# A change to a kernel

A Trainium2 kernel in raw Bass. Each change is traced through the code before it is run; then its result is given, and at the end why.

## The inputs

From the reference program:

~~~python
D_MODEL = 1024
BATCH = 1
SEQ = 2048
DEPTH = 1
DEC_BATCH = 1
DEC_SEQ = 32
PAST_LEN = 256
CHUNK = 64
N_META = 16
META_PAD = (-N_META) % CHUNK
HEAD_DIM = 64
A_HEADS = D_MODEL // 128
A_KV_HEADS = A_HEADS // 4
A_GROUP = A_HEADS // A_KV_HEADS
WINDOW = 128
WIN_CHUNKS = WINDOW // CHUNK
B_HEADS = D_MODEL // 256
SB_BLOCK = 128
C_HEADS = D_MODEL // 256
C_DK = HEAD_DIM
C_DV = HEAD_DIM
CONV_W = 4
GDN_CHUNK = 64
D_A = A_HEADS * HEAD_DIM
D_KV_A = A_KV_HEADS * HEAD_DIM
D_B = B_HEADS * HEAD_DIM
D_C = C_HEADS * C_DV
D_MIX = D_A + D_B + D_C
C_CONV = C_HEADS * (2 * C_DK + C_DV)
N_IN = D_A + 2 * D_KV_A + 3 * D_B + C_CONV + 2 * C_HEADS + D_MIX
RMS_EPS = 1e-6
NEG = -1e30
kernel_name = "hybrid_stream_swa_sb_gdn_step"
_drawn_inputs = setup_inputs
def setup_inputs(seed: int = 0) -> dict:
    key = jax.random.key(seed)
    ks = jax.random.split(key, 20)
    f32 = jnp.float32
    win_rows = min(WINDOW, PAST_LEN)
    nrm = lambda k, shape, scale: scale * jax.random.normal(k, shape, f32)
    dt = jnp.exp(jax.random.uniform(ks[15], (DEPTH, C_HEADS), f32, math.log(1e-3), math.log(1e-1)))
    return {
        'x_prompt': nrm(ks[0], (BATCH, SEQ, D_MODEL), 1.0),
        'x_sample': nrm(ks[1], (DEC_BATCH, DEC_SEQ, D_MODEL), 1.0),
        'cache_a_k': nrm(ks[2], (DEPTH, DEC_BATCH, win_rows, A_KV_HEADS, HEAD_DIM), 1.0),
        'cache_a_v': nrm(ks[3], (DEPTH, DEC_BATCH, win_rows, A_KV_HEADS, HEAD_DIM), 1.0),
        'cache_b_k': nrm(ks[4], (DEPTH, DEC_BATCH, PAST_LEN, B_HEADS, HEAD_DIM), 1.0),
        'cache_b_v': nrm(ks[5], (DEPTH, DEC_BATCH, PAST_LEN, B_HEADS, HEAD_DIM), 1.0),
        'state_c_conv': nrm(ks[6], (DEPTH, DEC_BATCH, CONV_W - 1, C_CONV), 1.0),
        'state_c_ssm': nrm(ks[7], (DEPTH, DEC_BATCH, C_HEADS, C_DK, C_DV), 0.1),
        'meta_tokens': nrm(ks[8], (N_META, D_MODEL), 1.0),
        'norm_pre': 1.0 + nrm(ks[9], (DEPTH, D_MODEL), 0.02),
        'norm_post': 1.0 + nrm(ks[10], (DEPTH, D_MODEL), 0.02),
        'w_in': nrm(ks[11], (DEPTH, D_MODEL, N_IN), D_MODEL ** -0.5),
        'w_out': nrm(ks[12], (DEPTH, D_MIX, D_MODEL), D_MIX ** -0.5),
        'sinks_a': nrm(ks[13], (DEPTH, A_HEADS), 0.5),
        'conv_c': nrm(ks[14], (DEPTH, CONV_W, C_CONV), CONV_W ** -0.5),
        'a_log_c': jnp.log(jax.random.uniform(ks[16], (DEPTH, C_HEADS), f32, 1.0, 16.0)),
        'dt_bias_c': dt + jnp.log(-jnp.expm1(-dt)),
        'onorm_c': 1.0 + nrm(ks[17], (DEPTH, C_DV), 0.02),
    }
def setup_inputs(seed=0):
    import zlib
    import numpy as np
    out = dict(_drawn_inputs(seed))
    spreads = {}
    factors = {}
    for name, (base, spread) in spreads.items():
        noise = np.random.default_rng([zlib.crc32(name.encode()), seed]).standard_normal(out[name].shape)
        drawn = base * np.exp(spread * noise) if base else spread * noise
        out[name] = __import__('jax').numpy.asarray(drawn.astype(out[name].dtype))
    for name, factor in factors.items():
        out[name] = (out[name] * factor).astype(out[name].dtype)
    return out
~~~

## The kernel

This version passes the check below. Parts that the changes do not touch are left out, as marked.

~~~python
from contextlib import ExitStack
import numpy as np
import concourse.bass as bass
from concourse import mybir
F32 = mybir.dt.float32
F32R = mybir.dt.float32r
BF16 = mybir.dt.bfloat16
ALU = mybir.AluOpType
ACT = mybir.ActivationFunctionType
AX = mybir.AxisListType
P = 128
D = 1024
KT = D // P
SEQ, NMETA, NSAMP, PAST, WIN = 2048, 16, 32, 256, 128
CH = 64
HD = 64
PAD = CH - NMETA
ROW0 = CH
SROW = ROW0 + SEQ
TILES = -(-(SROW + NSAMP) // P)
T = TILES * P
LAST = TILES - 1
SP0 = SROW - LAST * P
AH, AKV, BH, CHD = 8, 2, 4, 4
AG = AH // AKV
QA, KA, VA, QB, KB, VB, XC = 0, 512, 640, 768, 1024, 1280, 1536
AB, ZZ = 2304, 2312
VAW, VBW, ABW = 128, 256, 8
RV = VAW + VBW + ABW
SCALE = HD ** -0.5
NEG = -1e30
LN_EXP = "natural_log_exp_and_others"
BLOCKS = [(512 * b, min(512, T - 512 * b)) for b in range(-(-T // 512))]
NBLK = len(BLOCKS)
# ... lines 35 to 37 left out
CBLOCKS = [(CW * b, min(CW, T - CW * b)) for b in range(-(-T // CW))]
NB = len(CBLOCKS)
SBLOCKS = [(max(PAD, CW * b), min(CW * (b + 1), SROW + NSAMP) - max(PAD, CW * b)) for b in range(NB)]
RAWZ = KT
LEVELS = 6
C_ID, C_TRI, C_BLK, C_LO, C_HI = 0, 128, 256, 384, 512
C_CTRI, C_CID, C_LVL = 640, 640 + CH, 640 + 2 * CH
# ... lines 45 to 52 stand in the diff
    cf = np.zeros((P, NCF), np.float32)
    cf[:, C_ID:C_ID + P] = np.eye(P)
    cf[:, C_TRI:C_TRI + P] = same & (r[:, None] <= r[None, :])
    cf[:, C_BLK:C_BLK + P] = same
    cf[:, C_LO:C_LO + P] = (r < CH)[:, None]
    cf[:, C_HI:C_HI + P] = (r >= CH)[:, None]
    j, i = r[:, None] % CH, np.arange(CH)[None, :]
# ... lines 60 to 66 left out
    cb = np.zeros((P, NCB), np.float32)
    cb[:, M_ID:M_ID + P] = np.eye(P)
    cb[:, M_DT:M_DT + CH] = np.where(j <= i, 0, NEG)
    q, k = r[:, None], np.arange(2 * P)[None, :]
    win = np.where(q < CH, k < 3 * CH, k >= CH)
    cb[:, M_A:M_A + 2 * P] = np.where(win, 0, NEG)
# ... lines 73 to 79 stand in the diff
    with top:
        top.enter_context(nc.allow_non_contiguous_dma(reason="short vectors turned onto the partitions"))
        scope = [0]
        def fresh(name):
            scope[0] += 1
            return f"{name}_{scope[0]}"
        def sb(name, shape, dt=F32, st=top):
            return st.enter_context(nc.sbuf_tensor(fresh(name), shape, dt))
        def pb(name, shape, st):
            return st.enter_context(nc.psum_tensor(fresh(name), shape, F32))
        def sem(name, st):
            return nc.alloc_semaphore(name=fresh(name))
        cf = sb("cf", [P, NCF])
        cb = sb("cb", [P, NCB], BF16)
        base = sb("base", [P, KT // 2, T])
        base_flat = base[:, :, :].rearrange("p k t -> p (k t)")
# ... lines 96 to 101 stand in the diff
        eps = cf[:, C_EPS:C_EPS + 1]
        one = cf[:, C_ONE:C_ONE + 1]
        w_in = io["w_in"][0].rearrange("(k p) n -> p k n", p=P)
        def wide(ap, n, axis=1):
            a = ap.unsqueeze(axis)
            shape = list(a.shape)
            shape[axis] = n
            return a.to_broadcast(shape)
        def rows_and_conv(cx, acc, side, begun):
# ... lines 111 to 119 left out
            with ExitStack() as st:
# ... lines 121 to 152 left out
                (consts_in, taps_in, vectors_kept, vectors_turned, tails_turned, tails_copied, small_in, masks_in, cb_in, s0_in, zeroed, halo_zero, zero_ready, zero_out, w_high, w_low, sq_done, ln_done, rstd_done,
                 scaled, turned, kept, high, low, row_ready, row_kept, acc_ready, raw_kept, tapped, tap, halo_kept, copied, sample_tap, tail_kept,
                 conv_done, sig_done, silu_done, squared, ss_ready, ss_ln, rn_done, normed, gate_v, gate_s, sums, out_done) = (
                     sem(n, st) for n in names)
                x_in = [sem(f"x_in{i}", st) for i in range(2)]
                w_raw_in = [sem(f"w_raw_in{i}", st) for i in range(2)]
                split_out = [sem(f"split_out{i}", st) for i in range(2 * BT)]
                cv_out = [sem(f"cv_out{c}", st) for c in range(NC)]
# ... lines 161 to 183 left out
                with nc.Block() as block:
                    @block.sync
                    def _(sp):
# ... lines 187 to 215 left out
                        def store_conv(b, c):
                            c0, w = CBLOCKS[b]
# ... lines 218 to 448 left out
                    def _(dve):
                        def scale(n):
# ... lines 451 to 470 left out
                        def taps_of(u):
# ... lines 472 to 483 left out
                            if b == NB - 1:
                                at = SROW - CBLOCKS[b][0]
# ... lines 486 to 519 left out
                            dve.tensor_scalar(cx["beta"][:, :, :], cx["beta"][:, :, :], 1.0, None, ALU.add).then_inc(gate_v, 1)
# ... lines 521 to 575 left out
                    def _(pe):
                        def turn(n):
                            pe.wait_ge(scaled, n + 1)
                            for half in range(2):
                                if n:
                                    pe.wait_ge(kept, 2 * n - 1 + half)
                                for k in range(KT // 2):
                                    at = (half * KT // 2 + k) * P
# ... lines 584 to 651 left out
        class SideProjection:
            def __init__(self, st, acc, tiles, sizes):
# ... lines 654 to 661 left out
                loads, last_use, recent, first = [0, 0], {}, (NB - 2) % 2, 0
# ... lines 663 to 726 left out
            def load_rows(self, pool, done):
# ... lines 728 to 731 left out
                c0, width = SBLOCKS[self.order[self.step_end[step] - 1][1]]
# ... lines 733 to 735 left out
            def load(self, sp, t):
                if t >= len(self.tiles):
                    return
                at, segs = 0, self.tiles[t][0]
# ... lines 740 to 744 left out
            def store(self, sp, n):
                t, b, _ = self.order[n]
                c0, width = SBLOCKS[b]
# ... lines 748 to 758 left out
        def delta_net(cx, side, begun):
            with ExitStack() as st:
# ... lines 761 to 767 left out
                tg, dec, at, xt0, xc, rr, vn, oo, osq = (carve(4, CH) for _ in range(9))
# ... lines 769 to 811 left out
                with nc.Block() as block:
# ... lines 813 to 859 left out
                    def _(pe):
# ... lines 861 to 902 left out
                        def level_x(m, l):
                            pe.wait_ge(xh_kept, NL * m + l)
                            pe.wait_ge(y_kept, NL * m + l)
                            for a in range(2):
                                for c in range(2):
                                    for b in range(2):
                                        turned, y = xh[part(b), a, c], yh[part(b), c, a]
# ... lines 910 to 962 left out
                        for m in range(TILES + 1):
                            new, old = m < TILES, m > 0
# ... lines 965 to 1052 left out
                    def _(dve):
# ... lines 1054 to 1060 left out
                                dve.scalar_tensor_tensor(out=at[:, h, :], in0=b_kq[:, h % 2, h // 2, 1], scalar=cx["beta"][:, m, h:h + 1],
                                                         in1=dec[:, h, :], op0=ALU.mult, op1=ALU.mult).then_inc(at_ready, 1)
# ... lines 1063 to 1112 left out
                            dve.tensor_tensor(vn[half], b_vn[half, 0], cx["beta"][half, m, :].unsqueeze(2).to_broadcast([CH, 4, HD]),
                                              ALU.mult).then_inc(vn_kept, 1)
# ... lines 1115 to 1120 left out
                        def finish(m):
# ... lines 1122 to 1130 left out
                            dve.tensor_tensor(osq[:, :, :], oo[:, :, :], oo[:, :, :], ALU.mult).then_inc(o_squared, 1)
                            dve.wait_ge(o_squared, m + 1)
                            dve.tensor_reduce(oss[:, :], osq[:, :, :], AX.X, ALU.add).then_inc(o_rss, 1)
                        for m in range(TILES + 1):
                            new, old = m < TILES, m > 0
# ... lines 1136 to 1187 left out
        def window_attention():
            with ExitStack() as st:
                kc = sb("kc", [P, P], st=st)
                vc = sb("vc", [P, P], st=st)
# ... lines 1192 to 1199 left out
                b_pt = pb("b_pt", [P, 2, AG, P], st)
                b_o = pb("b_o", [P, 2, AG, P], st)
                names = ("cache_in sink_in turned kct_kept nsink_ready scores_ready max_ready bias_ready exp_done sink_biased sink_exp "
                         "den_ready recip_ready normed pt_ready pt_kept_act pt_kept_dve o_ready o_kept "
                         "swapped krow_turned krow_kept krow_out").split()
                (cache_in, sink_in, turned, kct_kept, nsink_ready, scores_ready, max_ready, bias_ready, exp_done, sink_biased, sink_exp,
# ... lines 1206 to 1211 stand in the diff
                units = [(m, s) for m in range(TILES + 1) for s in range(AG // 2)]
                slots = [(j, u) for u in range(2) for j in range(AKV)]
                N = len(units)
                def keys(m):
                    return P if m == 0 else (WIN + NSAMP if m == TILES else 2 * P)
                def rows_of(m):
                    return NSAMP if m == TILES else P
                def key_tiles(m, j):
# ... lines 1220 to 1222 left out
                    if m == TILES:
                        new = slice(SP0, SP0 + NSAMP)
                        return [(vc[:, d], slice(0, P), 0), (vA[new, LAST, d], new, WIN)]
                    return [(vA[:, m - 1, d], slice(0, P), 0), (vA[:, m, d], slice(0, P), P)]
                with nc.Block() as block:
                    @block.sync
                    def _(sp):
                        for i, n in enumerate(PIECES[:-1]):
                            rows = slice(n * P, PIECES[i + 1] * P)
                            sp.dma_start(reg[:, 0:5, rows], uT[0:5, :, rows].rearrange("k p t -> p k t")).then_inc(u_in[i], 16)
# ... lines 1233 to 1238 stand in the diff
                            sp.dma_start(mix[0:4, :, c0:c0 + w].rearrange("k p t -> p k t"), reg[:, 0:4, c0:c0 + w]).then_inc(spilled[b], 16)
                            sp.dma_start(reg[:, 4:6, c0:c0 + w], uT[7:9, :, c0:c0 + w].rearrange("k p t -> p k t")).then_inc(swapped, 16)
                            sp.wait_ge(spilled[b], 16)
                            sp.dma_start(reg[:, 0:2, c0:c0 + w], uT[5:7, :, c0:c0 + w].rearrange("k p t -> p k t")).then_inc(swapped, 16)
                        sp.wait_ge(swapped, 32 * SWAPPED)
                        sp.wait_ge(krow_kept, 1)
                        for n, m in enumerate((LAST - 1, LAST)):
# ... lines 1246 to 1249 left out
                    def _(pe):
                        def scores(n):
                            m, s = units[n]
                            R, K = rows_of(m), keys(m)
# ... lines 1254 to 1258 left out
                            q0 = SROW if m == TILES else m * P
                            for a in range(0, AG, 2):
                                if m < TILES:
                                    at = M_A0 if m == 0 else (M_A1 if m == 1 else M_A)
                                    pe.matmul(b_sc[:, n % 2, a:a + 2, 0:K], identb, wide(cb[:, at:at + K], 2), start=True, stop=False,
                                              skip_group_check=True)
                            for j, u in slots:
                                qh, at = reg[half[j], 2 * s + u, q0:q0 + R], 2 * j + u
                                if m < TILES:
                                    k0 = max(m - 1, 0) * P
# ... lines 1269 to 1274 left out
                        def turn(n):
                            m, s = units[n]
                            R = rows_of(m)
                            pe.wait_ge(normed, n + 1)
# ... lines 1279 to 1281 left out
                            for t, (_, part, k0) in enumerate(key_tiles(m, 0)):
                                kn = part.stop - part.start
# ... lines 1284 to 1286 left out
                        def values(n):
                            m, s = units[n]
                            R = rows_of(m)
                            pe.wait_ge(pt_kept_act, n + 1)
                            pe.wait_ge(pt_kept_dve, n + 1)
                            if n >= 4 and s == 0:
                                pe.wait_ge(o_kept, n // 2 - 1)
# ... lines 1294 to 1299 left out
                            last.then_inc(o_ready, 1)
                        for n in range(N + 3):
                            if n < N:
                                scores(n)
                            if n == 1:
                                pe.wait_ge(cache_in, 32)
                                pe.transpose(b_pt[:, 0, 0, :], kc[:, :], ident).then_inc(turned, 1)
                            if n == 2:
                                pe.wait_ge(kct_kept, 1)
# ... lines 1309 to 1316 left out
                    def _(act):
                        def exps(n):
                            m, s = units[n]
                            R, K = rows_of(m), keys(m)
# ... lines 1321 to 1323 left out
                            for g in range(AG):
                                act.activation(pr[0:R, n % 3, g, 0:K], b_sc[0:R, n % 2, g, 0:K], ACT.Exp, bias=nm[0:R, n % 3, g:g + 1],
                                               scale=SCALE, accum_out=den[0:R, n % 3, g:g + 1]).then_inc(exp_done, 1)
                            act.wait_ge(sink_biased, n + 1)
                            act.activation(se[0:R, n % 3, :], se[0:R, n % 3, :], ACT.Exp).then_inc(sink_exp, 1)
                        def keep(n):
                            m, s = units[n]
                            R = rows_of(m)
                            act.wait_ge(pt_ready, n + 1)
                            if n >= 2:
                                act.wait_ge(o_ready, n - 1)
                            act.activation(pt[:, n % 2, 0, :, 0:R], b_pt[:, 0, :, 0:R], ACT.Copy).then_inc(pt_kept_act, 1)
                        for n in range(N + 2):
                            if n >= 2:
                                keep(n - 2)
                            if n < N:
# ... lines 1340 to 1346 stand in the diff
                            x = pr[0:R, n % 3, :, 0:K]
                            pool.tensor_tensor(x, x, rd[0:R, n % 3, :].unsqueeze(2).to_broadcast([R, AG, K]), ALU.mult).then_inc(normed, 1)
                    @block.vector
                    def _(dve):
                        dve.wait_ge(sink_in, 16)
                        for s in range(2):
                            pairs = lambda ap: ap.rearrange("p (j g) -> p j g", j=AKV)
                            of = pairs(sink[:, :])[:, :, 2 * s:2 * s + 2]
                            dve.tensor_scalar(pairs(nsink[:, s, :]), of, -1.0, None, ALU.mult).then_inc(nsink_ready, 1)
                            dve.tensor_copy(pairs(psink[:, s, :]), of).then_inc(nsink_ready, 1)
                        dve.wait_ge(nsink_ready, 4)
                        def bias(n):
                            m, s = units[n]
                            R, K = rows_of(m), keys(m)
# ... lines 1361 to 1365 left out
                            dve.scalar_tensor_tensor(out=nm[0:R, n % 3, :], in0=mx[0:R, n % 3, :], scalar=-SCALE, in1=nsink[0:R, s],
                                                     op0=ALU.mult, op1=ALU.min).then_inc(bias_ready, 1)
                            dve.wait_ge(bias_ready, n + 1)
                            dve.tensor_tensor(se[0:R, n % 3, :], psink[0:R, s], nm[0:R, n % 3, :], ALU.add).then_inc(sink_biased, 1)
                        def norm(n):
                            m, s = units[n]
                            R, K = rows_of(m), keys(m)
                            dve.wait_ge(sink_exp, n + 1)
                            dve.wait_ge(exp_done, AG * (n + 1))
                            dve.tensor_tensor(den[0:R, n % 3, :], den[0:R, n % 3, :], se[0:R, n % 3, :], ALU.add).then_inc(den_ready, 1)
                            dve.wait_ge(den_ready, n + 1)
                            if n >= 3:
                                dve.wait_ge(normed, n - 2)
                            dve.reciprocal(rd[0:R, n % 3, :], den[0:R, n % 3, :]).then_inc(recip_ready, 1)
                        def keep(n):
                            m, s = units[n]
                            R = rows_of(m)
                            dve.wait_ge(pt_ready, n + 1)
                            if n >= 2:
                                dve.wait_ge(o_ready, n - 1)
# ... lines 1386 to 1390 left out
                        def keep_out(m):
                            dve.wait_ge(o_ready, 2 * m + 2)
                            q0, cnt = (SROW, NSAMP) if m == TILES else (m * P, SP0 if m == LAST else P)
                            dve.tensor_copy(reg[:, 0:AG, q0:q0 + cnt], b_o[:, m % 2, :, 0:cnt]).then_inc(o_kept, 1)
                        for n in range(N + 4):
# ... lines 1396 to 1401 left out
                            if n == 1:
                                dve.wait_ge(turned, 1)
                                dve.tensor_copy(kcT[:, :], b_pt[:, 0, 0, :]).then_inc(kct_kept, 1)
# ... lines 1405 to 1408 left out
        def stick_breaking():
            KC = 512
            TAIL = 12
            QS, KS = 0, 4
            with ExitStack() as st:
                kc = sb("kc", [P, 2, VBW], st=st)
# ... lines 1415 to 1421 stand in the diff
                b_w = pb("b_w", [P, 2, 4, P], st)
                b_o = pb("b_o", [P, 512], st)
                krow = sb("krow", [P, 2, 2 * VBW], st=st)
# ... lines 1425 to 1436 stand in the diff
                        if m == TILES:
                            steps.append((m, a, 0, PAST + NSAMP, True, True))
                            continue
                        L = (m + 1) * P
                        for k0 in range((L - 1) // KC * KC, -1, -KC):
                            steps.append((m, a, k0, min(KC, L - k0), k0 + KC >= L, k0 == 0))
                N = len(steps)
# ... lines 1444 to 1448 left out
                def row_base(s):
                    m = steps[s][0]
                    short = m == TILES or (m + 1) * P < HALF_ROW
                    return rowno[s] % 2 * HALF_ROW if short else 0
                def columns(s):
                    return row_base(s) + steps[s][2], row_base(s) + steps[s][2] + steps[s][3] + 1
                prod_free = []
# ... lines 1456 to 1459 left out
                krow_turned, krow_kept, krow_out = sem("krow_turned", st), sem("krow_kept", st), [sem(f"krow_out{i}", st) for i in range(2)]
# ... lines 1461 to 1465 left out
                def rows_of(m):
                    return NSAMP if m == TILES else P
                def key_tiles(s, hh):
                    m, a, k0, nk = steps[s][:4]
                    h = 2 * a + hh
# ... lines 1471 to 1477 stand in the diff
                    if s >= 2:
                        eng.wait_ge(o_ready, s - 1)
                    R = rows_of(steps[s][0])
                    tiles_ = key_tiles(s, hh)
                    full = [t for t, x in enumerate(tiles_) if x[1].stop - x[1].start == P]
                    first = copy(wt[:, s % 2, hh, 0:len(full), 0:R], b_w[:, hh, 0:len(full), 0:R])
                    if len(full) == len(tiles_):
                        first.then_inc(wt_kept[hh], 1)
                    else:
                        first.then_inc(part_kept, 1)
                        copy(wt[new, s % 2, hh, len(full), 0:R], b_w[0:NSAMP, hh, len(full), 0:R]).then_inc(wt_kept[hh], 1)
                with nc.Block() as block:
                    @block.sync
# ... lines 1491 to 1496 stand in the diff
                            sp.dma_start(reg[:, KS:KS + 2, c0:c0 + w], uT[7:9, :, c0:c0 + w].rearrange("k p t -> p k t")).then_inc(qk_in[b], 16)
                            sp.wait_ge(spilled[b], 16)
                            sp.dma_start(reg[:, QS:QS + 2, c0:c0 + w], uT[5:7, :, c0:c0 + w].rearrange("k p t -> p k t")).then_inc(qk_in[b], 16)
                        wo = io["w_out"][0]
                        pieces = [(w_raw[j * CH:(j + 1) * CH, g, :], wo[(j * AG + g) * HD:(j * AG + g + 1) * HD, :])
                                  for g in range(AG) for j in range(AKV)]
                        pieces += [(w_raw[:, k, :], wo[k * P:(k + 1) * P, :]) for k in range(AG, KT)]
                        for g in range(GROUPS):
                            sp.wait_ge(krow_kept, g + 1)
                            for m in key_group(g):
                                for dst, part in b_key_stores(m):
                                    sp.dma_start(dst, krow[part, g % 2, (m % 2) * VBW:(m % 2 + 1) * VBW]).then_inc(krow_out[g % 2], 16)
                            for dst, src in pieces[len(pieces) * g // GROUPS:len(pieces) * (g + 1) // GROUPS]:
                                sp.dma_start(dst, src).then_inc(wo_in, 16)
                        for i in range(2):
                            sp.wait_ge(krow_out[i], krow_transfers(i, GROUPS))
                        sp.wait_ge(wo_in, 16 * len(pieces))
                    @block.tensor
                    def _(pe):
                        def scores(s):
                            m, a, k0, nk, first, last_ = steps[s]
                            R = rows_of(m)
                            if first and a == 0 and m % 4 == 0 and SWAPPED <= m // 4 < NBLK:
# ... lines 1520 to 1528 stand in the diff
                                    half = slice(hh * CH, hh * CH + CH)
                                    pe.matmul(b_z[0:R, s % 2, hh, 0:PAST], reg[half, QS + a, q0:q0 + R], kcT[half, a, :], start=True, stop=True)
                                for hh in range(2):
                                    half = slice(hh * CH, hh * CH + CH)
                                    last = pe.matmul(b_z[0:R, s % 2, hh, PAST:nk], reg[half, QS + a, q0:q0 + R], reg[half, KS + a, SROW:SROW + NSAMP],
                                                     start=True, stop=False, skip_group_check=True)
                            else:
                                for hh in range(2):
                                    half = slice(hh * CH, hh * CH + CH)
                                    last = pe.matmul(b_z[0:R, s % 2, hh, 0:nk], reg[half, QS + a, q0:q0 + R], reg[half, KS + a, k0:k0 + nk],
                                                     start=True, stop=not masks, skip_group_check=True)
                            for hh in range(2):
                                for n, (at, mask) in enumerate(masks):
                                    w = min(P, nk - at)
                                    last = pe.matmul(b_z[0:R, s % 2, hh, at:at + w], identb[0:R, 0:R], cb[0:R, mask:mask + w], start=False,
# ... lines 1544 to 1557 stand in the diff
                            R = rows_of(m)
                            pe.wait_ge(wt_kept0, s + 1)
# ... lines 1560 to 1565 stand in the diff
                                    v, part, at = heads[hh][t]
                                    last = pe.matmul(b_o[hh * CH:hh * CH + CH, 0:R], v, wt[part, s % 2, hh, t, 0:R],
                                                     start=(first and t == 0), stop=(last_ and t == len(heads[0]) - 1))
                            last.then_inc(o_ready, 1)
# ... lines 1570 to 1575 stand in the diff
                                    last = pe.transpose(b_k[:, at:at + P], reg[:, KS + a, m * P:(m + 1) * P], ident)
                            last.then_inc(krow_turned, 1)
                        for s in range(N + 3):
# ... lines 1579 to 1585 stand in the diff
                                last.then_inc(turned, 1)
                            if s == 2:
                                pe.wait_ge(kct_kept, 1)
                            if 2 <= s < N + 2:
                                turn(s - 2)
                            if s < N:
                                if 0 <= s - (N - TAIL) < GROUPS:
# ... lines 1593 to 1595 left out
                    @block.scalar
                    def _(act):
                        def sigmoids(s):
                            m, a, k0, nk, first, last_ = steps[s]
                            R = rows_of(m)
                            act.wait_ge(z_ready, s + 1)
# ... lines 1602 to 1610 stand in the diff
                                act.wait_ge(krow_out[g % 2], krow_transfers(g % 2, g))
                            width = VBW * len(key_group(g))
                            act.activation(krow[:, g % 2, 0:width], b_k[:, 0:width], ACT.Copy).then_inc(krow_kept, 1)
                        for s in range(N + 2):
# ... lines 1615 to 1621 stand in the diff
                    @block.gpsimd
                    def _(pool):
                        def store_outputs(b, tiles_done):
# ... lines 1625 to 1639 stand in the diff
                    def _(dve):
                        def open_row(s):
# ... lines 1642 to 1648 stand in the diff
                            else:
                                dve.wait_ge(prod_ready, 2 * s)
                            dve.wait_ge(keep_ready, s + 1)
                        def scan(s, hh):
                            m, a, k0, nk, first, last_ = steps[s]
                            R, c0 = rows_of(m), row_base(s) + k0
                            kv = keepb[0:R, s % 2, hh, 0:nk][:, ::-1]
                            dve.tensor_tensor_scan(prod[0:R, hh, c0:c0 + nk][:, ::-1], kv, kv, prod[0:R, hh, c0 + nk:c0 + nk + 1],
                                                   ALU.mult, ALU.bypass).then_inc(prod_ready, 1)
# ... lines 1658 to 1678 stand in the diff
                mhi, mlo = (sb(n, [P, 3, KT, P], F32R, st=st) for n in ("mhi", "mlo"))
                zsig = sb("zsig", [P, 3, RAWZ, P], st=st)
                gpost = sb("gpost", [P, D], st=st)
                xres = sb("xres", [P, 3, D], st=st)
                ssq, lnv, rstd = (sb(n, [P, 3], st=st) for n in ("ssq", "lnv", "rstd"))
                yy = sb("yy", [P, 3, D], st=st)
                b_y = pb("b_y", [P, 3, D], st)
                mix_in, x_in, y_out = ([sem(f"{n}{i}", st) for i in range(3)] for n in ("mix_in", "x_in", "y_out"))
                names = "gpost_in w_hi w_lo z_sig z_gated gated m_hi m_lo y_ready sq_done ln_done rstd_done normed summed".split()
                (gpost_in, w_hi, w_lo, z_sig, z_gated, gated, m_hi, m_lo, y_ready, sq_done, ln_done, rstd_done, normed,
                 summed) = (sem(n, st) for n in names)
# ... lines 1690 to 1698 left out
                def steps(eng, step):
# ... lines 1700 to 1711 left out
                with nc.Block() as block:
                    @block.sync
                    def _(sp):
                        def load(n, s, q):
# ... lines 1716 to 1722 left out
                            elif exact(n) and n == LAST:
                                sp.dma_start(xres[0:SP0, s, :], xp[SEQ - SP0:SEQ, :]).then_inc(x_in[s], 16)
                                sp.dma_start(xres[SP0:SP0 + NSAMP, s, :], io["x_sample"][0]).then_inc(x_in[s], 16)
                            else:
                                sp.dma_start(xres[:, s, :], rows(xp, n, -CH)).then_inc(x_in[s], 32)
                        def step(ahead, has):
                            n, s, q = ahead(0)
                            if exact(n) and n == 1:
                                sp.dma_start(gpost[:, :], io["norm_post"].to_broadcast([P, D])).then_inc(gpost_in, 16)
# ... lines 1732 to 1783 left out
                    def _(dve):
                        def gate(n, s, q):
                            dve.wait_ge(mix_in[s], 32 * q + 32)
                            dve.wait_ge(z_gated, n + 1)
                            dve.tensor_tensor(mtile(s), mtile(s), ztile(s, KT), ALU.mult).then_inc(gated, 1)
                        def low(n, s, q):
                            dve.wait_ge(m_hi, n + 1)
                            dve.tensor_tensor(mlo[:, s], mtile(s), mhi[:, s].bitcast(F32), ALU.subtract).then_inc(m_lo, 1)
                        def norm(n, s, q):
                            dve.wait_ge(rstd_done, n + 1)
                            dve.scalar_tensor_tensor(out=yy[:, s], in0=b_y[:, s, :], scalar=rstd[:, s:s + 1], in1=gpost[:, :],
                                                     op0=ALU.mult, op1=ALU.mult).then_inc(normed, 1)
# ... lines 1796 to 1800 left out
                        for k in range(KT):
                            dve.wait_ge(w_hi, k + 1)
                            dve.tensor_tensor(wlo[:, k, :], w_raw[:, k, :], whi[:, k, :].bitcast(F32), ALU.subtract).then_inc(w_lo, 1)
# ... lines 1804 to 1810 left out
                    def _(pool):
                        def z_gate(n, s, q):
                            pool.wait_ge(z_sig, n + 1)
                            pool.tensor_tensor(ztile(s, RAWZ), ztile(s, RAWZ), zsig[:, s], ALU.mult).then_inc(z_gated, 1)
                        def result(n, s, q):
# ... lines 1816 to 1818 left out
                            pool.wait_ge(normed, n + 1)
                            pool.wait_ge(x_in[s], 32 * q + 32)
                            pool.tensor_tensor(yy[part, s], yy[part, s], xres[part, s, :], ALU.add).then_inc(summed, 1)
# ... lines 1822 to 1824 left out
                            elif exact(n) and n == LAST:
                                pool.dma_start(yp[SEQ - SP0:SEQ, :], yy[0:SP0, s]).then_inc(y_out[s], 16)
                                pool.dma_start(io["y_sample"][0], yy[SP0:SP0 + NSAMP, s]).then_inc(y_out[s], 16)
# ... lines 1828 to 1843 left out
        cx["S"] = sb("cx_S", [P, 2, 2, HD], st=mixers)
        pair = lambda c0, g: [(c0 + g * HD, HD), (c0 + (AG + g) * HD, HD)]
        tile = lambda c0: [(c0, P)]
        qk_tiles = [pair(QA, g) for g in range(AG)] + [tile(c) for c in (KA, QB, QB + P, KB, KB + P)]
        z_tiles = [(segs, sz[n]) for n, segs in enumerate([pair(ZZ, g) for g in range(AG)] + [tile(ZZ + AH * HD + i * P) for i in range(4)])]
        fill = ExitStack()
        acc = pb("acc", [P, 2, 512], fill)
        side = SideProjection(fill, acc, [(segs, uT[n]) for n, segs in enumerate(qk_tiles)] + z_tiles, (6, 6, 5))
        stage(rows_and_conv, cx, acc, side, 8)
# ... lines 1853 to 1858 stand in the diff
        stage(output)
_INS = ["x_prompt", "x_sample", "cache_a_k", "cache_a_v", "cache_b_k", "cache_b_v", "state_c_conv", "state_c_ssm", "meta_tokens",
        "norm_pre", "norm_post", "w_in", "w_out", "sinks_a", "conv_c", "a_log_c", "dt_bias_c", "onorm_c"]
_OUTS = [("y_prompt", (1, SEQ, D)), ("y_sample", (1, NSAMP, D)),
         ("p_a_k", (1, 1, WIN, AKV, HD)), ("p_a_v", (1, 1, WIN, AKV, HD)),
# ... lines 1864 to 1868 left out
def build(nc, arrays):
    io = {}
    for name, a in arrays.items():
        io[name] = nc.dram_tensor("in_" + name, a.shape, mybir.dt.from_np(a.dtype), kind="ExternalInput").ap()
    for name, shape in _OUTS:
        io[name] = nc.dram_tensor("out_" + name, shape, F32, kind="ExternalOutput").ap()
    for name, tiles in (("mix", KT), ("uT", 9), ("sz", KT), ("cv", 6)):
        io[name] = nc.dram_tensor(name + "_scratch", (tiles, P, T), F32, kind="Internal").ap()
    io["hs"] = nc.dram_tensor("hs_scratch", (2, KT, P, T), F32, kind="Internal").ap()
# ... lines 1878 to 1887 left out
~~~

## The check

Each version is built for the chip and then run in the instruction-level simulator with its race detector on. The run must end, and the outputs must be finite and agree with the reference within bounds. A version can fail by a data race, a semaphore race, a deadlock, NaN or inf, wrong values, a read of memory that it has not written, or a refusal by the build. The simulator fills memory that was never written with NaN and refuses most reads of bytes that still belong to an earlier tile.

## Change 1, to the kernel above

~~~diff
--- before.py
+++ after.py
@@ -45,8 +45,8 @@
 C_EPS = C_LVL + LEVELS * CH
 C_ONE = C_EPS + 1
 NCF = C_EPS + 2
-M_ID, M_DT, M_A0, M_A1, M_A, M_B, M_PAD = 0, 128, 192, 320, 576, 832, 960
-NCB = M_PAD + 128
+M_ID, M_DT, M_A0, M_A1, M_A, M_B = 0, 128, 192, 320, 576, 832
+NCB = M_B + 128
 def shape_constants():
     r = np.arange(P)
     same = r[:, None] // CH == r[None, :] // CH
@@ -73,7 +73,6 @@
     cb[:, M_A1:M_A1 + 2 * P] = np.where(win & (k >= PAD), 0, NEG)
     cb[:, M_A0:M_A0 + P] = np.where(win[:, P:] & (k[:, :P] >= PAD), 0, NEG)
     cb[:, M_B:M_B + P] = np.where(r[None, :] < r[:, None], 0, NEG)
-    cb[:, M_PAD:M_PAD + P] = np.where(r[None, :] >= PAD, 0, NEG)
     return cf, cb
 def stream_layer(nc, io):
     top = ExitStack()
@@ -96,6 +95,8 @@
         w_raw = base_flat[:, 0:KT * D].rearrange("p (k n) -> p k n", k=KT)
         mixers = top.enter_context(ExitStack())
         vrow = sb("vrow", [P, TILES, RV], st=mixers)
+        bcols = slice(VAW, VAW + VBW)
+        new = slice(SP0, SP0 + NSAMP)
         mix, uT, sz, hs, cv = io["mix"], io["uT"], io["sz"], io["hs"], io["cv"]
         ident = cf[:, C_ID:C_ID + P]
         identb = cb[:, M_ID:M_ID + P]
@@ -1206,6 +1207,8 @@
                  den_ready, recip_ready, normed, pt_ready, pt_kept_act, pt_kept_dve, o_ready, o_kept,
                  swapped, krow_turned, krow_kept, krow_out) = (sem(n, st) for n in names)
                 spilled = [sem(f"spilled{b}", st) for b in range(NBLK)]
+                vprev = sb("vprev", [P, TILES, VBW], st=st)
+                prev_in, dnew_done, diff_done, first_zero = (sem(n, st) for n in ("prev_in", "dnew_done", "diff_done", "first_zero"))
                 PIECES = [0, 1, 4, 8, 12, TILES]
                 u_in = [sem(f"u_in{i}", st) for i in range(len(PIECES) - 1)]
                 vA = vrow
@@ -1233,6 +1236,12 @@
                         sp.dma_start(kc[:, :], io["cache_a_k"][0, 0].rearrange("t h d -> t (h d)")).then_inc(cache_in, 16)
                         sp.dma_start(vc[:, :], io["cache_a_v"][0, 0].rearrange("t h d -> t (h d)")).then_inc(cache_in, 16)
                         sp.dma_start(sink[:, :], io["sinks_a"].to_broadcast([P, AH])).then_inc(sink_in, 16)
+                        sp.dma_start(vprev[1:P, :, :], vrow[0:P - 1, :, bcols]).then_inc(prev_in, 16)
+                        sp.dma_start(vprev[0:1, 1:TILES, :], vrow[P - 1:P, 0:LAST, bcols]).then_inc(prev_in, 16)
+                        sp.dma_start(vends[0:TILES, :], vrow[P - 1:P, :, bcols]).then_inc(prev_in, 16)
+                        sp.dma_start(vends[TILES:TILES + 1, :], vrow[SP0 + NSAMP - 1:SP0 + NSAMP, LAST, bcols]).then_inc(prev_in, 16)
+                        sp.dma_start(dnew[SP0 + 1:SP0 + NSAMP, :], vrow[SP0:SP0 + NSAMP - 1, LAST, bcols]).then_inc(prev_in, 16)
+                        sp.dma_start(dnew[SP0:SP0 + 1, :], io["cache_b_v"][0, 0, PAST - 1:PAST].rearrange("t h d -> t (h d)")).then_inc(prev_in, 16)
                         for b in range(SWAPPED):
                             c0, w = BLOCKS[b]
                             sp.wait_ge(o_kept, 4 * b + 5)
@@ -1340,7 +1349,17 @@
                                 exps(n)
                     @block.gpsimd
                     def _(pool):
+                        def value_differences(m):
+                            if m == 0:
+                                pool.wait_ge(prev_in, 96)
+                                pool.wait_ge(first_zero, 1)
+                                pool.tensor_tensor(dnew[new, :], dnew[new, :], vrow[new, LAST, bcols], ALU.subtract).then_inc(dnew_done, 1)
+                                pool.wait_ge(dnew_done, 1)
+                            pool.tensor_tensor(vrow[:, m, bcols], vprev[:, m, :], vrow[:, m, bcols], ALU.subtract).then_inc(diff_done, 1)
+                        pool.memset(vprev[0:1, 0, :], 0.0).then_inc(first_zero, 1)
                         for n, (m, s) in enumerate(units):
+                            if s == 0 and m >= 1:
+                                value_differences(m - 1)
                             R, K = rows_of(m), keys(m)
                             pool.wait_ge(exp_done, AG * (n + 1))
                             pool.wait_ge(recip_ready, n + 1)
@@ -1415,7 +1434,8 @@
                 vc = sb("vc", [P, 2, VBW], st=st)
                 kcT = sb("kcT", [P, 2, PAST], st=st)
                 keepb = sb("keepb", [P, 2, 2, KC], st=st)
-                beta = reg[:, 2:4, 0:3 * KC].rearrange("p h (s k) -> p s h k", s=3)
+                vcprev = sb("vcprev", [P, 2, VBW], st=st)
+                vend = sb("vend", [P, 2, TILES + 1], st=st)
                 prod = sb("prod", [P, 2, T + 1], st=st)
                 wt = sb("wt", [P, 2, 2, 4, P], st=st)
                 b_z = pb("b_z", [P, 2, 2, KC], st)
@@ -1425,12 +1445,11 @@
                 b_k = pb("b_k", [P, 2 * VBW], st)
                 spilled = [sem(f"spilled{b}", st) for b in range(NBLK)]
                 qk_in = [sem(f"qk_in{b}", st) for b in range(NBLK)]
-                names = ("cache_in turned kct_kept z_ready keep_ready beta_ready one_ready prod_ready w_ready wt_ready wt_kept0 wt_kept1 "
-                         "o_ready o_kept part_kept o_stored wo_in").split()
-                (cache_in, turned, kct_kept, z_ready, keep_ready, beta_ready, one_ready, prod_ready, w_ready, wt_ready, wt_kept0, wt_kept1,
-                 o_ready, o_kept, part_kept, o_stored, wo_in) = (sem(n, st) for n in names)
+                names = ("cache_in turned kct_kept z_ready keep_ready one_ready prod_ready wt_ready wt_kept0 wt_kept1 "
+                         "o_ready o_kept part_kept o_stored wo_in vend_ready vend_kept first_zero vc_done").split()
+                (cache_in, turned, kct_kept, z_ready, keep_ready, one_ready, prod_ready, wt_ready, wt_kept0, wt_kept1,
+                 o_ready, o_kept, part_kept, o_stored, wo_in, vend_ready, vend_kept, first_zero, vc_done) = (sem(n, st) for n in names)
                 wt_kept = (wt_kept0, wt_kept1)
-                new = slice(SP0, SP0 + NSAMP)
                 steps = []
                 for m in range(TILES + 1):
                     for a in range(2):
@@ -1471,7 +1490,7 @@
                     d = slice(VAW + h * HD, VAW + (h + 1) * HD)
                     if m == TILES:
                         dc = slice(h * HD, (h + 1) * HD)
-                        return [(vc[:, 0, dc], slice(0, P), 0), (vc[:, 1, dc], slice(0, P), P), (vrow[new, LAST, d], new, PAST)]
+                        return [(vc[:, 0, dc], slice(0, P), 0), (vc[:, 1, dc], slice(0, P), P), (dnew[new, dc], new, PAST)]
                     return [(vrow[:, k0 // P + t, d], slice(0, P), t * P) for t in range(nk // P)]
                 def keep_weights(eng, s, hh, copy):
                     eng.wait_ge(wt_ready, 2 * s + hh + 1)
@@ -1491,6 +1510,9 @@
                     def _(sp):
                         for name, dst in (("cache_b_k", kc), ("cache_b_v", vc)):
                             sp.dma_start(dst[:, :, :], io[name][0, 0].rearrange("(t p) h d -> p t (h d)", p=P)).then_inc(cache_in, 16)
+                        vrows = io["cache_b_v"][0, 0].rearrange("t h d -> t (h d)")
+                        sp.dma_start(vcprev[1:P, 0, :], vrows[0:P - 1, :]).then_inc(cache_in, 16)
+                        sp.dma_start(vcprev[:, 1, :], vrows[P - 1:2 * P - 1, :]).then_inc(cache_in, 16)
                         for b in range(SWAPPED, NBLK):
                             c0, w = BLOCKS[b]
                             sp.dma_start(mix[0:4, :, c0:c0 + w].rearrange("k p t -> p k t"), reg[:, 0:4, c0:c0 + w]).then_inc(spilled[b], 16)
@@ -1520,9 +1542,8 @@
                                 pe.wait_ge(qk_in[m // 4], 32)
                             if s >= 2:
                                 pe.wait_ge(keep_ready, s - 1)
-                                pe.wait_ge(beta_ready, s - 1)
                             q0 = SROW if m == TILES else m * P
-                            masks = ([(nk - P, M_B)] if first else []) + ([(0, M_PAD)] if last_ else [])
+                            masks = [(nk - P, M_B)] if first else []
                             if m == TILES:
                                 masks = [(PAST, M_B)]
                                 for hh in range(2):
@@ -1544,14 +1565,14 @@
                                                      stop=(n == len(masks) - 1), skip_group_check=True)
                             last.then_inc(z_ready, 1)
                         def turn(s):
-                            R = rows_of(steps[s][0])
-                            pe.wait_ge(w_ready, s + 1)
+                            R, c0 = rows_of(steps[s][0]), row_base(s) + steps[s][2]
                             for hh in range(2):
+                                pe.wait_ge(prod_ready, 2 * s + hh + 1)
                                 if s >= 1:
                                     pe.wait_ge(wt_kept[hh], s)
                                 for t, (_, part, at) in enumerate(key_tiles(s, hh)):
                                     kn = part.stop - part.start
-                                    last = pe.transpose(b_w[0:kn, hh, t, 0:R], beta[0:R, s % 3, hh, at:at + kn], ident[0:R, 0:R])
+                                    last = pe.transpose(b_w[0:kn, hh, t, 0:R], prod[0:R, hh, c0 + at:c0 + at + kn], ident[0:R, 0:R])
                                 last.then_inc(wt_ready, 1)
                         def values(s):
                             m, a, k0, nk, first, last_ = steps[s]
@@ -1560,6 +1581,8 @@
                             pe.wait_ge(wt_kept1, s + 1)
                             if first and rowno[s] >= 1:
                                 pe.wait_ge(o_kept, rowno[s])
+                            if m == TILES:
+                                pe.wait_ge(vc_done, 1)
                             heads = [key_tiles(s, hh) for hh in range(2)]
                             for t in range(len(heads[0])):
                                 for hh in range(2):
@@ -1570,6 +1593,8 @@
                         def turn_keys(g):
                             if g:
                                 pe.wait_ge(krow_kept, g)
+                            else:
+                                pe.wait_ge(vend_kept, 1)
                             for m in key_group(g):
                                 for a in range(2):
                                     at = (m % 2) * VBW + a * P
@@ -1579,7 +1604,11 @@
                             if s < N:
                                 scores(s)
                             if s == 0:
-                                pe.wait_ge(cache_in, 32)
+                                for a in range(2):
+                                    last = pe.transpose(b_k[:, a * (TILES + 1):(a + 1) * (TILES + 1)], vends[0:TILES + 1, a * P:(a + 1) * P],
+                                                        ident[0:TILES + 1, 0:TILES + 1])
+                                last.then_inc(vend_ready, 1)
+                                pe.wait_ge(cache_in, 64)
                                 for a in range(2):
                                     for t in range(2):
                                         last = pe.transpose(b_w[:, 0, 2 * a + t, :], kc[:, t, a * P:(a + 1) * P], ident)
@@ -1602,9 +1631,6 @@
                             if s >= 2:
                                 act.wait_ge(prod_ready, 2 * (s - 1))
                             act.activation(keepb[0:R, s % 2, :, 0:nk], b_z[0:R, s % 2, :, 0:nk], ACT.Sigmoid, scale=-SCALE).then_inc(keep_ready, 1)
-                            if s >= 3:
-                                act.wait_ge(wt_ready, 2 * (s - 2))
-                            act.activation(beta[0:R, s % 3, :, 0:nk], b_z[0:R, s % 2, :, 0:nk], ACT.Sigmoid, scale=SCALE).then_inc(beta_ready, 1)
                         def keep_keys(g):
                             act.wait_ge(krow_turned, g + 1)
                             if g >= 2:
@@ -1615,7 +1641,8 @@
                             if s < N:
                                 sigmoids(s)
                             if s >= 2:
-                                keep_weights(act, s - 2, 0, lambda o, i: act.activation(o, i, ACT.Copy))
+                                for hh in range(2):
+                                    keep_weights(act, s - 2, hh, lambda o, i: act.activation(o, i, ACT.Copy))
                             if s < N:
                                 if 0 <= s - (N - TAIL) < GROUPS:
                                     keep_keys(s - (N - TAIL))
@@ -1625,15 +1652,9 @@
                             c0, w = BLOCKS[b]
                             pool.wait_ge(o_kept, 2 * tiles_done)
                             pool.dma_start(mix[4:6, :, c0:c0 + w].rearrange("k p t -> p k t"), reg[:, QS:QS + 2, c0:c0 + w]).then_inc(o_stored, 16)
-                        for s, (m, a, k0, nk, first, last_) in enumerate(steps):
-                            if first and a == 0 and m > 1 and m % 4 == 1:
-                                store_outputs(m // 4 - 1, m - 1)
-                            R = rows_of(m)
-                            pool.wait_ge(prod_ready, 2 * s + 2)
-                            pool.wait_ge(beta_ready, s + 1)
-                            w = beta[0:R, s % 3, :, 0:nk]
-                            c = row_base(s) + k0 + 1
-                            pool.tensor_tensor(w, w, prod[0:R, :, c:c + nk], ALU.mult).then_inc(w_ready, 1)
+                        pool.memset(vcprev[0:1, 0, :], 0.0).then_inc(first_zero, 1)
+                        for b in range(NBLK - 1):
+                            store_outputs(b, 4 * (b + 1))
                         store_outputs(NBLK - 1, TILES + 1)
                         pool.wait_ge(o_stored, 16 * NBLK)
                     @block.vector
@@ -1642,7 +1663,7 @@
                             m, a, k0, nk, first, last_ = steps[s]
                             R, c0 = rows_of(m), row_base(s) + k0
                             if prod_free[s]:
-                                dve.wait_ge(w_ready, prod_free[s])
+                                dve.wait_ge(wt_ready, 2 * prod_free[s])
                             if first:
                                 dve.memset(prod[0:R, :, c0 + nk:c0 + nk + 1], 1.0).then_inc(one_ready, 1)
                                 dve.wait_ge(one_ready, rowno[s] + 1)
@@ -1658,21 +1679,24 @@
                         def keep_out(row):
                             m, a = row // 2, row % 2
                             q0, cnt = (SROW, NSAMP) if m == TILES else (m * P, SP0 if m == LAST else P)
-                            dve.tensor_copy(reg[:, QS + a, q0:q0 + cnt], b_o[:, 0:cnt]).then_inc(o_kept, 1)
+                            dve.tensor_scalar(reg[:, QS + a, q0:q0 + cnt], b_o[:, 0:cnt], vend[:, a, m:m + 1], None, ALU.add).then_inc(o_kept, 1)
                         for s in range(N + 4):
                             if s == 1:
                                 dve.wait_ge(turned, 1)
                                 dve.tensor_copy(kcT[:, :, :], b_w[:, 0, :, :].rearrange("p (a t) k -> p a (t k)", a=2)).then_inc(kct_kept, 1)
+                                dve.wait_ge(vend_ready, 1)
+                                dve.tensor_copy(vend[:, :, :], b_k[:, 0:2 * (TILES + 1)].rearrange("p (a m) -> p a m", a=2)).then_inc(vend_kept, 1)
+                                dve.wait_ge(cache_in, 64)
+                                dve.wait_ge(first_zero, 1)
+                                dve.tensor_tensor(vc[:, :, :], vcprev[:, :, :], vc[:, :, :], ALU.subtract).then_inc(vc_done, 1)
+                                dve.wait_ge(vend_kept, 1)
                             if s >= 4 and steps[s - 4][5]:
                                 dve.wait_ge(o_ready, s - 3)
                                 keep_out(rowno[s - 4])
                             if s < N:
                                 open_row(s)
-                                scan(s, 0)
-                            if 2 <= s < N + 2:
-                                keep_weights(dve, s - 2, 1, lambda o, i: dve.tensor_copy(o, i))
-                            if s < N:
-                                scan(s, 1)
+                                for hh in range(2):
+                                    scan(s, hh)
         def output():
             with ExitStack() as st:
                 whi, wlo = (sb(n, [P, KT, D], F32R, st=st) for n in ("whi", "wlo"))
@@ -1853,6 +1877,8 @@
         stage(delta_net, cx, side, 8)
         fill.close()
         reg = sb("reg", [P, 6, T], st=mixers)
+        vends = sb("vends", [TILES + 1, VBW], st=mixers)
+        dnew = sb("dnew", [P, VBW], st=mixers)
         stage(window_attention)
         stage(stick_breaking)
         mixers.close()
~~~

### Trace

1. The hunks, in order.
- Constants: `M_PAD` and its fill leave `cb`; `NCB` = 960.
- Outer names `bcols` = 128:384 and `new` = 64:96 (`SROW` 2112, `TILES` 17, `LAST` 16, `SP0` 64).
- `window_attention`: `vprev` [128,17,256]; semaphores `prev_in`, `dnew_done`, `diff_done`, `first_zero`.
- SP: six DMAs fill `vprev`, `vends`, `dnew` on `prev_in`.
- Pool: memset, then `value_differences` rewrites `dnew` and `vrow[:, m, bcols]`.
- `stick_breaking`: `beta`, `beta_ready`, `w_ready` go; `vcprev`, `vend` and four semaphores come; the sample tile uses `dnew`.
- SP: two more DMAs on `cache_in`.
- PE: no pad mask; `turn` reads `prod`; waits on `vc_done`, `vend_kept`; `vends` is transposed into `b_k`.
- ACT: second sigmoid goes; both `keep_weights` halves now stand here.
- Pool: product loop goes; one memset; stores.
- DVE: waits `wt_ready`; `keep_out` adds `vend`; `vc` is differenced.
- `vends`, `dnew` are allocated before both stages.

2. Is the algebra the same? The scan gives P[k] = keep[k]·P[k+1] with P[L] = 1, and beta = 1 − keep. The old sum Σ (P[k+1] − P[k])·v[k] equals v[L−1] + Σ P[k]·(v[k−1] − v[k]) with v[−1] = 0. `turn` reads `prod[0:R, hh, c0 + at:...]`, which is P[k] unshifted, and the pool writes `vprev` minus `vrow`. Masked keys have keep = 1 and telescope over at most 128 fp32 terms. Signs and shift agree.

3. End terms. `vends[m]` is row 127 of tile m, key L−1 for L = (m+1)·128. For the sample L = 288 and `vends[17]` is row 95 of tile 16, the last new row. The transposes take [18,128] to [128,18] at columns 0:18 and 18:36 of `b_k`, so `vend[p, a, m]` is channel a·128+p. `b_o` partition hh·64+d holds head 2a+hh, the same channel. For the sample, `vcprev[:, 1]` holds rows 127..254 against `vc[:, 1]` rows 128..255, `vcprev[1:P, 0]` holds rows 0..126, and `dnew[64]` is cache row 255. Every index is one behind, as required.

4. Does dropping `M_PAD` change values? Pad keys 0..47 are scanned last, so they do not alter P of real keys. Their terms sum to Σ beta·P·v over pad rows, which is zero only if those rows of `vrow` are zero. The writer of `vrow` is left out. NaN is excluded by printed lines: the old `values` matmul read those rows and rows 96..127 of tile 16, and a zero weight does not hide NaN.

5. `prev_in`. Six increments of 16 give 96, and the only wait is `pool.wait_ge(prev_in, 96)`, the full count. The DMAs read `vrow` before the pool overwrites it because of that wait. Writers of `vprev`: partitions 1..127 for all tiles, partition 0 for tiles 1..16, and the memset for partition 0, tile 0. These are disjoint and complete, and `first_zero` orders the memset. The 127-partition DMA runs on one engine with 127·17 = 2159 runs, far under the 65,535 that the Trainium skill, DMA: Bandwidth & Descriptors, gives as the limit. The `vends[0:TILES]` DMA has a [1,17,256] source and a [17,256] destination, 4352 elements each. Both sides take partitions from dim 0 only. On unequal ranks the Trainium skill does not say.

6. Pool differences. `value_differences(m - 1)` runs at m = 1..17, so tiles 0..16 are each differenced once. `dnew` reads `vrow[new, LAST, bcols]` at tile 0's call, and `pool.wait_ge(dnew_done, 1)` stands before any rewrite. PE reads of `vA` in this stage use the A columns below 128, outside `bcols`. All operands are SBUF, legal for GpSimd. `diff_done` is never waited on; the readers are in the next block, and `stage` is left out. The stores of the B values to the outputs are also left out. The local `new` in `key_tiles` does not shadow the name for `value_differences`.

7. `cache_in` now totals 4·16 = 64, and both PE and DVE wait for 64. DVE also waits `first_zero` 1 before reading `vcprev`, and `values` waits `vc_done` 1 for steps 80 and 81. Step count: rows take 1,2,3,4,5 steps for m 0–3, 4–7, 8–11, 12–15, 16, so 2·(40+5)+2 = 92. That corrects the numbers: the sample steps are 90 and 91.

8. PSUM banks. `b_z` 4, `b_w` 2, `b_o` 1, `b_k` 1 make 8, unchanged. `b_k`: PE writes then raises `vend_ready`, DVE copies then raises `vend_kept`, and `turn_keys(0)` waits `vend_kept` 1 before writing again. `b_w`: DVE reads bank 0 at trip 1, and PE holds on `kct_kept` before `turn(0)`. `turn(s)` half hh waits `wt_kept[hh]` ≥ s, the ACT copy of that bank. `b_z`: the sigmoid is now the only reader, so `keep_ready` ≥ s−1 replaces `beta_ready` fully. `keep_out` has one PSUM input and an SBUF scalar, with `dve.wait_ge(vend_kept, 1)` ahead of it.

9. `prod`. Read after write: `pe.wait_ge(prod_ready, 2 * s + hh + 1)` is 1, 2 at s = 0 and 183, 184 at s = 91, the total of DVE's increments. Write after read: `wt_ready` rises twice per `turn`, so `2 * prod_free[s]` matches the old count of `w_ready`. The new read spans c0..c0+nk−1, inside `columns(s)` = (c0, c0+nk+1). The loop that fills `prod_free` is left out. The next step's scan only reads column c0 as its seed and writes below it.

10. Can the longer chain deadlock? Worst case, `open_row(s)` needs `turn(s−1)`, in PE trip s+1. Before it PE runs `scores(s+1)`, needing `keep_ready` ≥ s, whose sigmoid needs scans of s−3. `turn(s−1)` needs `keep_weights(s−2)`, ACT trip s, behind `sigmoids(s)`, which needs `scores(s)` and scans of s−2. The call of `values` is left out; `range(N + 3)` allows a lag of 3. Then `values(s−3)` in trip s needs `keep_out` of step s−4, which DVE issues in trip s before `open_row(s)`, waiting `o_ready` ≥ s−3, met by `values(s−4)`. At s = 4: `values(1)` needs `o_kept` 1, `keep_out(0)` needs `o_ready` 1 from `values(0)` in trip 3. Every edge points backward.

11. Removed pool loop. Its stores fired at m = 5, 9, 13, 17 for b = 0..3 with `o_kept` 8, 16, 24, 32. The new loop gives `2 * 4 * (b + 1)`, the same values, then 36 for b = 4. Its `beta_ready` and `prod_ready` waits guarded only `beta`, which is gone.

12. Space. `vprev` takes 17,408 bytes per partition, `vcprev` 2,048, `vends` and `dnew` 1,024 each. The printed large tensors `base`, `vrow`, `reg` total 113,696 bytes; the full total cannot be formed.

13. No printed line yields a fault. The riskiest new access is the PE read of `prod`, closed by the `prod_ready` wait and by `dve.wait_ge(wt_ready, 2 * prod_free[s])`. Residual risks lie in unseen lines: non-zero pad rows or a later store of `vrow` (wrong values), the shape of the `vends` DMA (refusal), the block boundary (race). The version should pass.

Verdict before the run: it passes the check (chance of passing: 68 in 100).

### Result

The version failed with a data race.

~~~text
RaceCondition: Serialization hazard (Pool instruction with Q7 core 4 reading SBUF partitions 64-79 then Pool instruction with Q7 core 0 reading SBUF partitions 64-79): the earlier instruction is Pool instruction #255 and engine Pool is only synchronized with Pool instructions through #254 when the current instruction issues; two Q7 cores both reading, or both writing, the same 16 SBUF partitions at the same time can corrupt data and hang the Pool engine (seen on trn2 hardware). Make the Pool engine wait for the earlier instruction's completion before it issues the current one.
Earlier instruction:
I-13569 :  PL TensorTensor wait:S[recip_ready_188]>=2 out=[dt.float32@pr_166_set+1024:[[3072, 128], [256, 4], [1, 128]]] in=[dt.float32@pr_166_set+1024:[[3072, 128], [256, 4], [1, 128]], dt.float32@rd_172_set+4:[[12, 128], [1, 4], [0, 128]]] op=AluOpType.mult  update:S[normed_189]++1
Current instruction:
I-13572 :  PL TensorTensor wait:S[first_zero_208]>=1 out=[dt.float32@dnew_158_set+16384:[[256, 32], [1, 256]]] in=[dt.float32@dnew_158_set+16384:[[256, 32], [1, 256]], dt.float32@vrow_4_set+432896:[[6664, 32], [1, 256]]] op=AluOpType.subtract  update:S[dnew_done_206]++1
~~~

## Trying a fix

The message names two Pool reads of partitions 64-79. The earlier, #255, waits `recip_ready` 2, so it is the multiply of unit n = 1 on `pr` and `rd`: 128 partitions from 0, where core 4 serves 64-79. The current one is change 1's subtraction on `dnew[new, :]`: 32 partitions from 64, where core 0 serves 64-79. It is issued at n = 2, in `value_differences(0)`, after waits on `prev_in` and `first_zero` only; neither covers the multiply. Pool program order does not hold one core for another. A repair can wait for that multiply: units 0 and 1 raise `normed` to 2. Moving `dnew` to partition 0 would break its match with `wt[part, ...]`. The following `vrow` subtraction already waits `dnew_done`; the other printed Pool compute operands in both stages that change 1 touches start at partition 0.

~~~diff
--- before.py
+++ after.py
@@ -1353,4 +1353,5 @@
                             if m == 0:
                                 pool.wait_ge(prev_in, 96)
+                                pool.wait_ge(normed, 2)
                                 pool.wait_ge(first_zero, 1)
                                 pool.tensor_tensor(dnew[new, :], dnew[new, :], vrow[new, LAST, bcols], ALU.subtract).then_inc(dnew_done, 1)
~~~

At n = 2 exactly two multiplies have been issued, so `normed` reaches 2 without any later instruction, and the wait cannot deadlock. The third increment follows the wait on Pool itself. Core 4 has then finished with partitions 64-79 before core 0 starts, and `dnew_done` guards the way back. No space or count changes. What remains is a fault that the race hid: pad rows of `vrow`, a left-out store, or the block boundary. Chance of passing: 77 in 100.

The patched version passed the check.

The run confirms that `pool.wait_ge(normed, 2)` removes the reported race and that no further fault shows; the patched version was not run on a chip. The patch cures the fault by real order. It gives up only the overlap of the `dnew` subtraction with unit 1's multiply. The faults that the forecast feared at left-out lines did not appear.

## Why change 1 failed

The message itself gives the rule: two Q7 cores must not both read, or both write, the same 16 partitions at the same time. The Trainium skill, GPSIMD Engine Reference, agrees that consecutive Pool instructions are no barrier between cores. Before the change the multiplies of this block all started at partition 0, so one core kept each group of partitions. The message reports corruption and hangs on trn2; the chip was not run.

The trace in hindsight. Step 6 visited the line and closed it on its tensors: "All operands are SBUF, legal for GpSimd." It checked the instruction after the `dnew` subtraction (`pool.wait_ge(dnew_done, 1)`) but never the one before it on the Pool queue. It assumed that neighbouring Pool instructions on unrelated tensors need no order.

The printed code showed the gap. Step 1 had `new` = 64:96, and the call `value_differences(m - 1)` at m = 1 directly follows unit 1's multiply. That one Q7 core may run ahead of another would have raised the question.

Step 13's "No printed line yields a fault" is therefore false, and so is its "Residual risks lie in unseen lines": both instructions and the waits between them are printed. None of the residual risks that it lists stopped the patched version. Step 7 first puts the sample steps at 80 and 81, which is wrong, and then corrects them to 90 and 91. With that correction, the counts in steps 5, 7, 9, 11 and 12 recount correctly.

Two smaller sentences are also false, without bearing on the result. Step 9's "The next step's scan only reads column c0 as its seed and writes below it" holds only inside a row: where a row ends, the next step begins another row, and its order rests on the `prod_free` wait, whose fill is left out. Step 11 says that the removed loop's waits guarded only `beta`, but its `prod_ready` wait also guarded the loop's read of `prod`; PE now does that read behind its own `prod_ready` wait.

To carry over. When a change adds or moves a GpSimd compute instruction, or drops a wait near one, count the Q7 cores from the start partition of each operand. Compare it with every Pool compute instruction that may still be running beside it, not only the one directly in front. Where different cores would both read, or both write, the same 16 partitions, the later instruction needs a wait on the completion of the earlier one, even if the tensors are unrelated. `tensor_tensor` operands that start at different partitions but share no partitions do not meet this hazard. Waits on semaphores that do not depend on that completion, such as `prev_in` and `first_zero` here, do not count.
